# A change to a kernel

A Trainium2 kernel in raw Bass. Each change is traced through the code before it is run; then its result is given, and at the end why.

## The inputs

From the reference program:

~~~python
D_MODEL = 2048
BATCH = 1
SEQ = 256
DEPTH = 2
N_MIXERS = 2
NORM_EPS = 1e-6
ATT_HEADS = 16
ATT_HEAD_DIM = D_MODEL // ATT_HEADS
ATT_WIDTH = ATT_HEADS * ATT_HEAD_DIM
MOBA_BLOCK = 256
MOBA_TOPK = 3
MOBA_QCHUNK = 16
ROPE_THETA = 10000.0
MLSTM_HEADS = 8
MLSTM_V_WIDTH = 2 * D_MODEL
MLSTM_V_DIM = MLSTM_V_WIDTH // MLSTM_HEADS
MLSTM_QK_DIM = MLSTM_V_DIM // 2
MLSTM_QK_WIDTH = MLSTM_HEADS * MLSTM_QK_DIM
MLSTM_CONV = 4
MLSTM_CHUNK = 64
MLSTM_IN_WIDTH = 2 * MLSTM_QK_WIDTH + 3 * MLSTM_V_WIDTH + 2 * MLSTM_HEADS
kernel_name = "hybrid_moba_mlstm_adaln"
_drawn_inputs = setup_inputs
def setup_inputs(seed: int = 0) -> dict:
    key = jax.random.key(seed)
    ks = jax.random.split(key, 16)
    d = D_MODEL
    n_att = (DEPTH + 1) // 2
    n_ml = DEPTH // 2
    nrm = jax.random.normal
    x = nrm(ks[0], (BATCH, SEQ, d), jnp.float32)
    c = nrm(ks[1], (BATCH, d), jnp.float32)
    norm_w = 1.0 + 0.02 * nrm(ks[2], (DEPTH, d), jnp.float32)
    ada_w = nrm(ks[3], (DEPTH, d, 3 * d), jnp.float32) * d ** -0.5
    ada_b = 0.02 * nrm(ks[4], (DEPTH, 3 * d), jnp.float32)
    att_w_in = nrm(ks[5], (n_att, d, 4 * ATT_WIDTH), jnp.float32) * d ** -0.5
    att_q_norm = 1.0 + 0.02 * nrm(ks[6], (n_att, ATT_HEAD_DIM), jnp.float32)
    att_k_norm = 1.0 + 0.02 * nrm(ks[7], (n_att, ATT_HEAD_DIM), jnp.float32)
    att_w_out = nrm(ks[8], (n_att, ATT_WIDTH, d), jnp.float32) * ATT_WIDTH ** -0.5
    mlstm_w_in = nrm(ks[9], (n_ml, d, MLSTM_IN_WIDTH), jnp.float32) * d ** -0.5
    i_bias = 0.1 * nrm(ks[10], (n_ml, MLSTM_HEADS), jnp.float32)
    f_bias = 3.0 + 3.0 * jax.random.uniform(ks[11], (n_ml, MLSTM_HEADS), jnp.float32)
    mlstm_gate_b = jnp.concatenate([i_bias, f_bias], axis=-1)
    mlstm_conv_w = nrm(ks[12], (n_ml, MLSTM_CONV, 2 * MLSTM_QK_WIDTH), jnp.float32) * MLSTM_CONV ** -0.5
    mlstm_norm_w = 1.0 + 0.02 * nrm(ks[13], (n_ml, MLSTM_V_WIDTH), jnp.float32)
    mlstm_w_out = nrm(ks[14], (n_ml, MLSTM_V_WIDTH, d), jnp.float32) * MLSTM_V_WIDTH ** -0.5
    return {"x": x, "c": c, "norm_w": norm_w, "ada_w": ada_w, "ada_b": ada_b,
            "att_w_in": att_w_in, "att_q_norm": att_q_norm, "att_k_norm": att_k_norm,
            "att_w_out": att_w_out, "mlstm_w_in": mlstm_w_in, "mlstm_gate_b": mlstm_gate_b,
            "mlstm_conv_w": mlstm_conv_w, "mlstm_norm_w": mlstm_norm_w, "mlstm_w_out": mlstm_w_out}
def setup_inputs(seed=0):
    import zlib
    import numpy as np
    out = dict(_drawn_inputs(seed))
    spreads = {}
    factors = {'norm_w': 6.063, 'att_q_norm': 8.0, 'att_k_norm': 8.0, 'mlstm_norm_w': 8.0}
    for name, (base, spread) in spreads.items():
        noise = np.random.default_rng([zlib.crc32(name.encode()), seed]).standard_normal(out[name].shape)
        drawn = base * np.exp(spread * noise) if base else spread * noise
        out[name] = __import__('jax').numpy.asarray(drawn.astype(out[name].dtype))
    for name, factor in factors.items():
        out[name] = (out[name] * factor).astype(out[name].dtype)
    return out
~~~

## The kernel

This version passes the check below. Parts that the changes do not touch are left out, as marked.

~~~python
from contextlib import ExitStack
import concourse.bass as bass
from concourse import mybir
ALU = mybir.AluOpType
ACT = mybir.ActivationFunctionType
AX = mybir.AxisListType
F32 = mybir.dt.float32
F32R = mybir.dt.float32r
BF16 = mybir.dt.bfloat16
P = 128
D = 2048
SEQ = 256
NT = SEQ // P
KT = D // P
EPS = 1e-6
H0, HD = 16, 128
G0 = 4
HG = H0 // G0
H1, DK, DV = 8, 256, 512
# ... lines 20 to 25 left out
NC = 512
KG = 2
UNIT = KT // KG
BODY = 5 * UNIT
HEAD = 4 * UNIT
LEAD = 5
ADA_SLOTS = 4
ADA_START = 8
CHUNKS = D // NC
Q_, K_, V_, Z_, O_ = range(5)
# ... lines 36 to 49 left out
LAST0 = GROUP0[G0 - 1] + BODY
# ... lines 51 to 57 left out
NG0 = len(ORDER0)
# ... lines 59 to 66 left out
def build(nc, x, c, norm_w, ada_w, ada_b, att_w_in, att_q_norm, att_k_norm, att_w_out,
# ... lines 68 to 75 left out
    out_v = out[0].rearrange("(t p) n -> p t n", p=P)
    ctx = ExitStack()
    with ctx:
        def sb(name, shape, dt=F32):
            return ctx.enter_context(nc.sbuf_tensor(name, shape, dt))
        raw = sb("raw", [P, LEAD, KG * NC])
        w_hi = sb("w_hi", [P, LEAD, KG * NC], F32R)
        w_lo = sb("w_lo", [P, LEAD, KG * NC], F32R)
# ... lines 84 to 87 left out
        y_hi = sb("y_hi", [P, 4, SEQ], F32R)
        y_lo = sb("y_lo", [P, 4, SEQ], F32R)
        stream = sb("stream", [P, NT, D])
        ada_raw = sb("ada_raw", [P, ADA_SLOTS, 2, NC])
        ada_acc = sb("ada_acc", [P, 2, 2, NC])
        ada_bias = sb("ada_bias", [P, 2, NC])
        gate = sb("gate", [P, D])
# ... lines 95 to 191 left out
        y_hi_last, y_lo_last = h_hi[:, 0:4, :], h_lo[:, 0:4, :]
        scaled = ada_raw[:, 0]
        ada_slot = [ada_raw[:, i] for i in range(ADA_SLOTS)] + [ada_more[:, i] for i in range(2)] + [
# ... lines 195 to 200 left out
        both = [ctx.enter_context(nc.psum_tensor(f"proj{a}", [P, NT, NC], F32)) for a in range(2)]
        mixes = [ctx.enter_context(nc.psum_tensor(f"mix{a}", [P, 2, NC], F32)) for a in range(2)]
        proj = [[both[a][:, t, :] for t in range(NT)] for a in range(2)]
        mix = [mixes[i // 2][:, i % 2, :] for i in range(4)]
        def sem(name):
            return ctx.enter_context(nc.semaphore(name))
        consts_in, rows_in, norms_in, gates_in = (sem(n) for n in (
            "consts_in", "rows_in", "norms_in", "gates_in"))
        x_in, x_again, ones_set, rows_turned = (sem(n) for n in (
            "x_in", "x_again", "ones_set", "rows_turned"))
        cond_ready, rows_out, masks_ready, rope_table = (sem(n) for n in (
            "cond_ready", "rows_out", "masks_ready", "rope_table"))
        pad_zeroed, half_set, hi_ready, lo_ready = (sem(n) for n in (
            "pad_zeroed", "half_set", "hi_ready", "lo_ready"))
        granule_used, ada_tile, ada_bias_in, ada_summed = (sem(n) for n in (
            "granule_used", "ada_tile", "ada_bias_in", "ada_summed"))
        gate_out, mod_out, bias_zeroed, in_evac = (sem(n) for n in (
            "gate_out", "mod_out", "bias_zeroed", "in_evac"))
        out_part, out_evac, xsq_ready, xss_ready = (sem(n) for n in (
            "out_part", "out_evac", "xsq_ready", "xss_ready"))
        xrs_step, xn_act, xn_dve, ht_done = (sem(n) for n in (
            "xrs_step", "xn_act", "xn_dve", "ht_done"))
        h_act, h_ready, rope_part, rope_done = (sem(n) for n in (
            "h_act", "h_ready", "rope_part", "rope_done"))
        qk_rs_step, qkt_done, qkT_ready, s0_done = (sem(n) for n in (
            "qk_rs_step", "qkt_done", "qkT_ready", "s0_done"))
        max_step, p0_ready, inv0_ready, pt0_done = (sem(n) for n in (
            "max_step", "p0_ready", "inv0_ready", "pt0_done"))
        pT0_ready, pv0_done, y_done, yt_done = (sem(n) for n in (
            "pT0_ready", "pv0_done", "y_done", "yt_done"))
        y_hi_ready, y_lo_ready, gate_hi_ready, gate_lo_ready = (sem(n) for n in (
            "y_hi_ready", "y_lo_ready", "gate_hi_ready", "gate_lo_ready"))
        gates_done, g_step, g_act, gate_zeroed = (sem(n) for n in (
            "gates_done", "g_step", "g_act", "gate_zeroed"))
        row_step, a_stored, a_in, bc_masked = (sem(n) for n in (
            "row_step", "a_stored", "a_in", "bc_masked"))
        m_done, mask_step = (sem(n) for n in ("m_done", "mask_step"))
        neg_m_ready, floor_ready, conv_step, qk1_ready = (sem(n) for n in (
            "neg_m_ready", "floor_ready", "conv_step", "qk1_ready"))
        s1_done, d1_ready, p1_ready, den_step = (sem(n) for n in (
            "s1_done", "d1_ready", "p1_ready", "den_step"))
        pt1_done, pT1_ready, pv1_done, sq1_ready = (sem(n) for n in (
# ... lines 243 to 248 stand in the diff
            "xnT_act", "z_copied", "z_added", "z_ready", "xsq_dve", "h_full_ready", "x1_sum"))
        qk_turned, qk_padded = (sem(n) for n in ("qk_turned", "qk_padded"))
        v1_hi_ready, pT1_hi_ready = (sem(n) for n in ("v1_hi_ready", "pT1_hi_ready"))
        c_in, conv_turned, norm_turned = (sem(n) for n in ("c_in", "conv_turned", "norm_turned"))
        raw_in = [ctx.enter_context(nc.semaphore(f"raw_in{i}")) for i in range(LEAD)]
        ada_in = [ctx.enter_context(nc.semaphore(f"ada_in{i}")) for i in range(ADA_START)]
        def wait(eng, sem, value):
            if not isinstance(value, int) or value > 0:
                eng.wait_ge(sem, value)
        def number(it, c):
            return it * BODY + c
        def two_loads(n):
            later = n - NG0 - HEAD
            return NG0 <= n < NG0 + UNIT or 0 <= later < (H1 - 1) * BODY and later % BODY < UNIT
        def fills(it, c):
            if isinstance(it, int):
                it, c = 0, number(it, c)
            same = range(c % LEAD, c + 1, LEAD)
            body = range(NG0 + HEAD, NG0 + HEAD + UNIT)
            return it * (BODY // LEAD + sum(n % LEAD == c % LEAD for n in body)) + sum(1 + two_loads(n) for n in same)
        MOD, GATE = 0, 1
# ... lines 270 to 274 left out
        Z_COPIES = ((0, 3), (1, 6), (2, 9), (3, 13))
# ... lines 276 to 281 left out
        def takes0():
            at = {}
            spans = ((-LEAD, 14, KT), (9, 2, 5), (11, 10, 11), (21, 2, 5), (23, 13, 11), (40, 103, 6 * KT))
# ... lines 285 to 287 left out
                    at.setdefault(first + a * places // count, []).append(n)
                    n += 1
            return at
        TAKES0 = takes0()
        def ada_at(count, span):
            at = {}
# ... lines 294 to 300 stand in the diff
        def late0(g):
            return 1 if g == 1 else 0
        def pair0(u, g, r):
            if u == O_:
                a = r // 2 + (g == 0)
            elif g == 0 and u < V_:
                a = u
            elif g == 0 and u == V_:
                return mixes[0]
            elif in_parts(u, g):
                if r < 6 and not (g == 1 and u == Z_ and r >= 4) or (u, g) == (Z_, 0):
                    return mixes[1]
                a = (u, g) == (Z_, 2)
            else:
                a = u + (g < 3)
            return both[a % 2]
        def load_raw(sp, it, c, src):
            wait(sp, lo_ready, number(it, c) - LEAD + 1)
            sp.dma_start(raw[:, c % LEAD, :].rearrange("p (t n) -> p t n", t=KG), src
                         ).then_inc(raw_in[c % LEAD], 16)
        def load0(sp, c):
            u, g, r = ORDER0[c]
            if u == O_:
                load_out(sp, w_out0, g, 0, c, r)
            else:
                load_raw(sp, 0, c, w_in0[:, KG * r:KG * r + KG, u * D + g * NC:u * D + (g + 1) * NC])
        def load_in1(sp, h, it, c, i):
            u, t0 = i // UNIT, KG * (i % UNIT)
            if u == 0:
                wait(sp, lo_ready, number(it, c) - LEAD + 1)
                dst = raw[:, c % LEAD, :].rearrange("p (t j n) -> p t j n", t=KG, j=2)
                for j in range(2):
                    sp.dma_start(dst[:, :, j, :], w_in1[:, t0:t0 + KG, bass.ds(h * DK + j * QK1, DK)]
                                 ).then_inc(raw_in[c % LEAD], 16)
            else:
                load_raw(sp, it, c, w_in1[:, t0:t0 + KG, bass.ds(2 * QK1 + (u - 1) * VW1 + h * DV, NC)])
        def load_out(sp, w, g, it, c, q):
            t0 = KG * (q % 2)
            load_raw(sp, it, c, w[:, bass.ds(g * 4 + t0, KG), (q // 2) * NC:(q // 2 + 1) * NC])
# ... lines 340 to 345 left out
        def load_ada(sp, n):
# ... lines 347 to 350 left out
            cols = [slice(0, 2), slice(b * NC, (b + 1) * NC)] if kind == MOD else \
                [slice(2, 3), slice(b * 2 * NC, (b + 1) * 2 * NC)]
            if n % KT == 0:
                wait(sp, ada_tile, n - KT + 1)
                bias = ada_bias[0:1] if kind == MOD else ada_bias[0:1].rearrange("p s n -> p (s n)")
                sp.dma_start(bias, ada_rows[layer:layer + 1, cols[0], cols[1]]).then_inc(ada_bias_in, 16)
# ... lines 357 to 360 left out
            sp.dma_start(dst, ada[layer][:, n % KT, cols[0], cols[1]]).then_inc(ada_in[slot_of(n)], 16)
        def sp_group1(sp, it, at={}):
            for i in range(BODY):
                if i < HEAD:
                    load_in1(sp, it + 1, it, NG0 + HEAD + i, i)
                else:
                    load_out(sp, w_out1, it, it, NG0 + HEAD + i, i - HEAD)
                for a in at.get(i - LEAD, []):
                    load_ada(sp, ADA_GATE1 + KT + a)
        def sp_program(sp):
# ... lines 371 to 374 left out
            for n in range(KT):
# ... lines 376 to 379 left out
                for q in X_AFTER.get(n, []):
                    sp.dma_start(stream[:, :, q * NC:(q + 1) * NC], x_v[:, :, q * NC:(q + 1) * NC]).then_inc(x_in, 16)
            sp.wait_ge(conv_turned, 1)
            for i in range(-LEAD, NG0 - LEAD):
                load0(sp, i + LEAD)
# ... lines 385 to 397 left out
                if i == X_AGAIN:
                    sp.wait_ge(ada_tile, ADA_GATE1)
                    for q in range(CHUNKS):
                        sp.dma_start(ada_raw[:, q], x_v[:, :, q * NC:(q + 1) * NC]).then_inc(x_again, 16)
            for i in range(HEAD):
                load_in1(sp, 0, 0, NG0 + i, i)
                for a in AT_GATE1[0].get(i - LEAD, []):
                    if a == 0:
                        sp.wait_ge(x1_chunk, CHUNKS)
                    load_ada(sp, ADA_GATE1 + a)
            sp_group1(sp, 0, AT_GATE1[1])
            with sp.Fori(1, H1 - 2) as it:
                sp_group1(sp, it)
            sp_group1(sp, H1 - 2)
# ... lines 412 to 422 stand in the diff
            act.activation(w_hi[:, c % LEAD, :], raw[:, c % LEAD, :], ACT.Copy).then_inc(hi_ready, 1)
# ... lines 424 to 429 stand in the diff
                act.activation(xn[:, t, q * NC:(q + 1) * NC], stream[:, t, q * NC:(q + 1) * NC],
                               ACT.Square, scale=float(D) ** -0.5, accum_out=xsq[:, t, q:q + 1]
                               ).then_inc(xsq_ready, 1)
        def norm_act(act, layer):
            act.wait_ge(xrs_step, layer + 1)
            for q in range(CHUNKS):
# ... lines 436 to 438 left out
                act.activation(xn[:, 0, q * NC:(q + 1) * NC], stream[:, 0, q * NC:(q + 1) * NC],
# ... lines 440 to 448 left out
        def h_make(act, layer, q):
            act.wait_ge(mod_out, q // 2 + 1 if layer == 0 else 2 * CHUNKS)
            if layer:
                act.wait_ge(ht_done, UNIT + q + 1)
            else:
                act.wait_ge(xnT_act, q + 1)
            wait(act, h_ready, UNIT * layer + q - 1)
# ... lines 456 to 466 left out
        def z_copy(act, j, c):
            act.wait_ge(granule_used, c + 1)
            act.activation(parts[j], mixes[1][:], ACT.Copy).then_inc(z_copied, 1)
# ... lines 470 to 476 left out
        def qk_evac(act, g, u, c):
            act.wait_ge(granule_used, c + 1)
            ps = pair0(u, g, UNIT - 1)
            act.activation(qk_in[:, u].rearrange("p t h d -> p t (h d)"), ps[:], ACT.Copy)
            wait(act, in_evac, in0(g, u) - 1)
            for t in range(NT):
                for h in range(HG):
                    i = (u * NT + t) * HG + h
                    op = act.activation(dump0[:, t, h], ps[:, t, h * HD:(h + 1) * HD],
                                        ACT.Square, accum_out=qk_ss[:, i:i + 1])
            op.then_inc(in_evac, 1)
        def vz_evac(act, g, u, c, dst, func=ACT.Copy):
            act.wait_ge(granule_used, c + 1)
            act.activation(dst, pair0(u, g, UNIT - 1)[:], func).then_inc(in_evac, 1)
        def copy_evac(act, u, end, dst, func=ACT.Copy):
            act.wait_ge(granule_used, end)
            act.activation(dst, both[u % 2][:], func).then_inc(in_evac, 1)
# ... lines 494 to 512 left out
        def y_hi_act(act, n, scales=None, y_hi=y_hi[:]):
            act.wait_ge(yt_done, n + 1)
            if scales is None:
                op = act.activation(y_hi.rearrange("p (a f) s -> p a (f s)", a=2), mixes[1][:], ACT.Copy)
# ... lines 517 to 521 left out
        def gate_evac(act, bank, b):
            act.wait_ge(gate_summed, b + 1)
            act.activation(gate[:, (b % CHUNKS) * NC:(b % CHUNKS + 1) * NC], mix[bank][:], ACT.Copy
                           ).then_inc(gate_out, 1)
        def qk_copy(act, h, end):
            act.wait_ge(granule_used, end)
            act.activation(qk_tok, both[0][:], ACT.Copy).then_inc(in_evac, 1)
# ... lines 529 to 548 left out
        def v1_evac(act, h, end):
            act.wait_ge(granule_used, end)
            act.activation(v1_hi[:], both[1][:], ACT.Copy).then_inc(v1_hi_ready, 1)
# ... lines 552 to 556 left out
        def act_group1(act, h, it, base):
            def end(u):
                return number(it, base + UNIT * (u + 1))
            return {7: [lambda: qk_copy(act, h, end(0))],
# ... lines 561 to 563 left out
                    15: [lambda: v1_evac(act, h, end(1))],
                    18: [lambda: pT1_evac(act, h)],
                    20: [lambda: squares1(act, h)],
                    23: [lambda: copy_evac(act, 2, end(2), o1, ACT.Sigmoid)],
                    31: [lambda: copy_evac(act, 3, end(3), z1, ACT.Silu)]}
        def run(eng, prepare, it, base, n, tasks, start=0, first={}):
            for i in range(start, n):
                for task in first.get(i, []):
                    task()
                prepare(eng, it, base + i + LEAD)
                for task in tasks.get(i, []):
                    task()
        def merged(*tables):
            out = {}
            for t in tables:
                for i, tasks in t.items():
                    out.setdefault(i, []).extend(tasks)
            return out
        def gate_tasks(fn, places, b0):
            return {p: [lambda j=j, bank=bank: fn(bank, b0 + j)] for j, (p, bank) in enumerate(places)}
        def act_program(act):
# ... lines 585 to 589 left out
            for q in range(CHUNKS):
                squares(act, 0, q)
            norm_act(act, 0)
            for q in range(UNIT):
                xnT_evac(act, q)
            layer0 = merged(
                {-5: [lambda: h_make(act, 0, 0)], -4: [lambda: h_make(act, 0, 1)]},
                {i: [lambda b=b: h_make(act, 0, 2 * b), lambda b=b: h_make(act, 0, 2 * b + 1)]
                 for i, b in SUM_AFTER.items()},
# ... lines 599 to 602 left out
                *[{GROUP0[g] + 7: [lambda g=g: q_evac(act, g, GROUP0[g] + 7)],
                   GROUP0[g] + 15: [lambda g=g: qk_evac(act, g, 1, GROUP0[g] + 15)],
                   GROUP0[g] + late0(g) + 20: [lambda g=g: qkT_evac(act, g)],
                   GROUP0[g] + late0(g) + 23: ([] if g == 1 else [lambda g=g: vz_evac(act, g, V_, GROUP0[g] + 23, v0)])
                   + [lambda g=g: exp0(act, g)],
                   GROUP0[g] + late0(g) + 27: [lambda g=g: pT0_evac(act, g)]} for g in range(1, G0)],
# ... lines 609 to 618 stand in the diff
            run(act, hi, 0, NG0, HEAD, merged(
                {8: [lambda: gates_evac(act), lambda: gates_log(act)], 12: [lambda: floor_exp(act)]},
                act_group1(act, 0, 0, NG0),
                gate_tasks(lambda bank, b: gate_evac(act, bank, b), SUM_GATE1, CHUNKS)))
            run(act, hi, 0, NG0 + HEAD, BODY, merged(
                {1: [lambda: y_hi_act(act, G0, 0)]}, act_group1(act, 1, 0, NG0 + HEAD),
                gate_tasks(lambda bank, b: gate_evac(act, bank, b), SUM_GATE1, CHUNKS + 2)))
            with act.Fori(1, H1 - 2) as it:
                run(act, hi, it, NG0 + HEAD, BODY, merged(
                    {1: [lambda: y_hi_act(act, it + G0, it)]}, act_group1(act, it + 1, it, NG0 + HEAD)))
            it = H1 - 2
            run(act, hi, it, NG0 + HEAD, BODY, merged(
                {1: [lambda: y_hi_act(act, it + G0, it)],
                 34: [lambda: y_hi_act(act, G0 + H1 - 1, H1 - 1, y_hi_last)]},
                act_group1(act, H1 - 1, it, NG0 + HEAD)))
            run(act, hi, 0, NG0 + HEAD + (H1 - 1) * BODY, UNIT - LEAD, {})
        def lo(dve, it, c):
            dve.wait_ge(hi_ready, number(it, c) + 1)
            dve.tensor_tensor(w_lo[:, c % LEAD, :], raw[:, c % LEAD, :], w_hi[:, c % LEAD, :].bitcast(F32),
                              ALU.subtract).then_inc(lo_ready, 1)
        def take_ada(dve, n):
# ... lines 640 to 652 left out
            dve.scalar_tensor_tensor(out=sum_, in0=w, scalar=cond[:, t:t + 1], in1=other,
                                     op0=ALU.mult, op1=ALU.add).then_inc(ada_tile, 1)
        def mod_evac(dve, bank, k, layer, b):
            dve.wait_ge(ada_summed, k + 1)
            at = slice(b * 4 + layer * KT, b * 4 + layer * KT + 4)
            dve.tensor_copy(shift_flat[:, at], mix[bank][:, 0:4])
            dve.scalar_tensor_tensor(out=scale_flat[:, at], in0=mix[bank][:, 4:8], scalar=1.0, in1=norm_c[:, at],
                                     op0=ALU.add, op1=ALU.mult).then_inc(mod_out, 1)
        def z_add(dve, j, c, sem_, value):
            dve.wait_ge(granule_used, c + 1)
            dve.wait_ge(sem_, value)
            dve.tensor_tensor(parts[j], pair0(*ORDER0[c])[:], parts[j], ALU.add).then_inc(z_added, 1)
        def norm_sum(dve, layer):
# ... lines 666 to 669 left out
            dve.tensor_reduce(xss, xsq, AX.X, ALU.add).then_inc(xss_ready, 1)
        def norm_scale(dve, layer):
            dve.wait_ge(xrs_step, layer + 1)
            for q in range(CHUNKS):
# ... lines 674 to 676 left out
                dve.tensor_scalar(xn[:, 1, q * NC:(q + 1) * NC], stream[:, 1, q * NC:(q + 1) * NC],
                                  xrs[:, 1:2], None, ALU.mult).then_inc(xn_dve, 1)
        def h_rest(dve, layer, q):
            if by_both(layer, q):
                if layer:
                    dve.wait_ge(ht_done, UNIT + q + 1)
# ... lines 683 to 685 left out
                for k in range(2):
# ... lines 687 to 690 left out
                    op = dve.tensor_scalar(h_full[:, q % 2, k * SEQ:(k + 1) * SEQ], src,
                                           scale_c[:, layer, kt:kt + 1], shift_c[:, layer, kt:kt + 1], ALU.mult, ALU.add)
# ... lines 693 to 698 left out
        def rope_tables(dve):
            dve.wait_ge(norms_in, 48)
            half = HD // 2
            for i in range(2):
                for t in range(NT):
                    dve.tensor_tensor(rope_a[:, i, t, :], trig[:, 0, t, :], qk_norm[:, i, :], ALU.mult)
# ... lines 705 to 708 left out
        def rope(dve, g, u):
# ... lines 710 to 717 left out
            dve.tensor_tensor(dst, src, a.to_broadcast([P, NT, HG, HD]), ALU.mult)
            dve.tensor_tensor(swapped[:, :, :, 0:half], src[:, :, :, half:HD],
                              b[:, :, :, 0:half].to_broadcast([P, NT, HG, half]), ALU.mult)
            op = dve.tensor_tensor(swapped[:, :, :, half:HD], src[:, :, :, 0:half],
                                   b[:, :, :, half:HD].to_broadcast([P, NT, HG, half]), ALU.mult)
# ... lines 723 to 725 left out
            op = dve.tensor_tensor(dst.rearrange(flat), dst.rearrange(flat), swapped.rearrange(flat), ALU.add)
            if u == 1:
# ... lines 728 to 731 left out
                op = dve.tensor_tensor(dst.rearrange("p t h d -> p (t h) d"), dst.rearrange("p t h d -> p (t h) d"),
                                       rs, ALU.mult)
            op.then_inc(rope_done, 1)
        def max0(dve, g):
# ... lines 736 to 740 left out
            dve.tensor_scalar(q_scale, qk_rs[:, 0:8], SCALE0, None, ALU.mult).then_inc(max_step, 1)
            dve.wait_ge(max_step, 2 * g + 1)
            dve.scalar_tensor_tensor(out=neg_max, in0=row_max, scalar=-1.0, in1=q_scale,
                                     op0=ALU.mult, op1=ALU.mult).then_inc(max_step, 1)
# ... lines 745 to 747 left out
        def y0_out(dve, g):
# ... lines 749 to 754 left out
            for t in range(NT):
                for h in range(HG):
                    i = t * HG + h
                    op = dve.scalar_tensor_tensor(out=y0[:, t, h * HD:(h + 1) * HD], in0=mix[t][:, h * HD:(h + 1) * HD],
                                                  scalar=inv_sum[:, i:i + 1],
                                                  in1=z0[g][:, t, h * HD:(h + 1) * HD], op0=ALU.mult,
                                                  op1=ALU.mult)
            op.then_inc(y_done, 1)
        def y_lo_dve(dve, n, scales=None, y_hi=y_hi[:], y_lo=y_lo[:]):
            dve.wait_ge(y_hi_ready, n + 1)
            if scales is None:
                halves = "p (a f) s -> p a (f s)"
                op = dve.tensor_tensor(y_lo.rearrange(halves, a=2), mixes[1][:],
                                       y_hi.rearrange(halves, a=2).bitcast(F32), ALU.subtract)
            else:
                for f in range(4):
                    src = mix[2 + f // 2][:, (f % 2) * SEQ:(f % 2 + 1) * SEQ]
                    op = dve.scalar_tensor_tensor(out=y_lo[:, f, :], in0=src, scalar=vnorm_c[:, bass.ds(scales * 4 + f, 1)],
                                                  in1=y_hi[:, f, :].bitcast(F32), op0=ALU.mult, op1=ALU.subtract)
            op.then_inc(y_lo_ready, 1)
        def gate_both(q):
            return gate[:, q * NC:(q + 1) * NC].rearrange("p (o n) -> p o n", o=1).to_broadcast([P, NT, NC])
        def out_evac0(dve, o, q, c):
            dve.wait_ge(granule_used, c + 1)
            dve.wait_ge(out_evac, o * CHUNKS + (q + 2))
            x_q = stream[:, :, q * NC:(q + 1) * NC]
            dve.tensor_tensor(x_q, pair0(O_, o, 2 * q)[:], x_q, ALU.add).then_inc(out_evac, 1)
        def out_evac1(dve, o, q, end):
            dve.wait_ge(granule_used, end)
            dve.wait_ge(out_evac, o * CHUNKS + (q + 2))
            dve.tensor_tensor(scaled, both[q % 2][:], gate_both(q), ALU.mult).then_inc(out_part, 1)
            dve.wait_ge(out_part, (o - G0) * CHUNKS + (q + 1))
            x_q = stream[:, :, q * NC:(q + 1) * NC]
            dve.tensor_tensor(x_q, scaled, x_q, ALU.add).then_inc(out_evac, 1)
        def x1_base(dve, q):
            dve.wait_ge(out_evac, 2 + CHUNKS * (G0 - 2) + q + 1)
            dve.wait_ge(gate_out, q + 1)
            dve.wait_ge(x_again, 16 * CHUNKS)
            x_q = stream[:, :, q * NC:(q + 1) * NC]
            dve.tensor_tensor(x_q, x_q, gate_both(q), ALU.mult).then_inc(x1_step, 1)
            dve.wait_ge(x1_step, q + 1)
            dve.tensor_tensor(x_q, x_q, ada_raw[:, q], ALU.add).then_inc(x1_sum, 1)
        def layer0_end(dve, q, c):
            dve.wait_ge(granule_used, c + 1)
            dve.wait_ge(x1_sum, q + 1)
            last = ada_raw[:, q]
            dve.tensor_tensor(last, pair0(O_, G0 - 1, 2 * q)[:], gate_both(q), ALU.mult).then_inc(out_evac, 1)
# ... lines 802 to 807 stand in the diff
            x_t = stream[:, 1, q * NC:(q + 1) * NC]
            dve.scalar_tensor_tensor(out=xn[:, 1, q * NC:(q + 1) * NC], in0=x_t, scalar=1.0 / D, in1=x_t,
                                     op0=ALU.mult, op1=ALU.mult, accum_out=xsq[:, 1, q:q + 1]).then_inc(xsq_dve, 1)
        def conv(dve, h, tap):
            if tap == 0:
                dve.wait_ge(qk_padded, h + 1)
            for j in range(4):
                w = conv_flat[:, bass.ds(h * (2 * TAPS) + ((j // 2) * (QK1 // P) + j % 2) * TAPS + tap, 1)]
                src = qk_pad[:, j, tap:tap + SEQ]
                if tap == 0:
                    op = dve.tensor_scalar(cv[:, j, :], src, w, None, ALU.mult)
                else:
                    dve.wait_ge(conv_step, h * 16 + (4 * tap + j - 3))
                    op = dve.scalar_tensor_tensor(out=cv[:, j, :], in0=src, scalar=w, in1=cv[:, j, :],
                                                  op0=ALU.mult, op1=ALU.add)
                op.then_inc(conv_step, 1)
        def p1_out(dve, h):
            dve.wait_ge(s1_done, h + 1)
            dve.wait_ge(d1_ready, h + 1)
            for t in range(NT):
                a, b = (0, P) if t == 0 else (P, 3 * P)
                op = dve.scalar_tensor_tensor(out=p1[:, a:b], in0=mix[0][:, a:b], scalar=SCALE1, in1=decay[:, a:b],
                                              op0=ALU.mult, op1=ALU.mult, accum_out=den1[:, t:t + 1])
            op.then_inc(p1_ready, 1)
            dve.wait_ge(p1_ready, h + 1)
            dve.scalar_tensor_tensor(out=inv1, in0=den1, scalar=-1.0, in1=den1, op0=ALU.mult, op1=ALU.max
# ... lines 834 to 842 left out
        def v1_rest(dve, h):
            dve.wait_ge(v1_hi_ready, h + 1)
            dve.tensor_tensor(v1_lo[:], both[1][:], v1_hi[:].bitcast(F32), ALU.subtract).then_inc(in_evac, 1)
# ... lines 846 to 848 left out
        def y1_part(dve, h):
            dve.wait_ge(coef_step, 6 * h + 6)
            dve.wait_ge(in_evac, 4 * h + (IN0 + 3))
            for t in range(NT):
                op = dve.scalar_tensor_tensor(out=y1[:, t, :], in0=mix[2 + t][:], scalar=coef1[:, t:t + 1],
                                              in1=o1[:, t, :], op0=ALU.mult, op1=ALU.mult)
            op.then_inc(y_part, 1)
        def y1_out(dve, h):
            dve.wait_ge(y_part, h + 1)
            dve.wait_ge(in_evac, 4 * h + (IN0 + 4))
            for t in range(NT):
                op = dve.tensor_tensor(y1[:, t, :], y1[:, t, :], z1[:, t, :], ALU.mult)
# ... lines 861 to 894 left out
        def gates_a(dve):
            dve.wait_ge(g_act, 1)
            dve.scalar_tensor_tensor(out=e_row, in0=f_row, scalar=-1.0, in1=f_row, op0=ALU.mult, op1=ALU.min
                                     ).then_inc(g_step, 1)
        def gates_rows(dve):
# ... lines 900 to 903 left out
            dve.tensor_tensor_scan(out=cum_f, data0=log_f, data1=log_f, initial=0.0, op0=ALU.add, op1=ALU.min
# ... lines 905 to 911 left out
            dve.tensor_tensor(m_tot, cum_f, m_row, ALU.add).then_inc(row_step, 1)
        def bc_mask(dve):
            dve.wait_ge(a_in, 16)
            below = const[:, C_MASK:C_MASK + P].rearrange("p (o n) -> p o n", o=1).to_broadcast([P, H1, P])
            dve.tensor_tensor(a_bc[:, :, 0:P], a_bc[:, :, P:2 * P], below, ALU.add)
            dve.tensor_tensor(a_bc[:, :, 2 * P:3 * P], a_bc[:, :, 2 * P:3 * P], below, ALU.add).then_inc(bc_masked, 1)
        def dve_group1(dve, h, y_at):
            return merged({9 + tap: [lambda tap=tap: conv(dve, h, tap)] for tap in range(TAPS)},
                          {15: [lambda: p1_out(dve, h), lambda: v1_rest(dve, h)],
                           18: [lambda: pT1_rest(dve, h)], 25: [lambda: y1_part(dve, h)], y_at: [lambda: y1_out(dve, h)]})
        def dve_program(dve):
# ... lines 923 to 935 left out
            outs = [GROUP0[g + 1] - UNIT for g in (1, 2)] + [LAST0 - UNIT]
            layer0 = merged(
                {-5: [lambda: mod_evac(dve, 3, 0, 0, 0), lambda: h_rest(dve, 0, 0)]},
                {i: [lambda b=b: mod_evac(dve, 3, b, 0, b)] for i, b in SUM_AFTER.items()},
# ... lines 940 to 947 left out
                {GROUP0[1] + 35: [lambda: y_lo_dve(dve, 1)], GROUP0[2] + 34: [lambda: y_lo_dve(dve, 2)],
                 GROUP0[3] + 34: [lambda: y_lo_dve(dve, 3, None, y_hi_last, y_lo_last)]},
                {i + 1: [lambda k=k: mod_evac(dve, 3, k, 1, k - 4)] for i, k in SUM_MOD1.items()},
                {i: [lambda n=n: take_ada(dve, n) for n in ns] for i, ns in TAKES0.items()},
                {-4: [lambda: h_rest(dve, 0, 1)]},
                {i: [lambda q=q: x1_base(dve, q)] for q, i in enumerate((147, 148, 150, 152))})
            sums = merged(
                *[{i + 1: [lambda b=b: h_rest(dve, 0, 2 * b)], i + 2: [lambda b=b: h_rest(dve, 0, 2 * b + 1)]}
                  for i, b in SUM_AFTER.items()],
                {args[1]: [lambda args=args: z_add(dve, *args)] for args in Z_ADDS},
                {first + 2 * q + 1: [lambda o=o, q=q, first=first: out_evac0(dve, o, q, first + 2 * q + 1)]
# ... lines 959 to 965 stand in the diff
            norm_sum(dve, 1)
            norm_scale(dve, 1)
            for q in range(4, UNIT):
                h_rest(dve, 1, q)
                if q < 7:
                    lo(dve, 0, NG0 + q - 2)
            dve.wait_ge(pad_zeroed, 1)
            run(dve, lo, 0, NG0, HEAD, merged(
                {8: [lambda: gates_a(dve)], 9: [lambda: gates_rows(dve)], 13: [lambda: bc_mask(dve)]},
                dve_group1(dve, 0, 31),
                {i: [lambda a=a: take_ada(dve, ADA_GATE1 + a) for a in g] for i, g in AT_GATE1[0].items()}))
            def evacs1(it):
                return {HEAD + 2 * q + 1: [lambda q=q: out_evac1(dve, it + G0, q, number(it, NG0 + HEAD + HEAD + 2 * q + 2))]
                        for q in range(CHUNKS)}
            run(dve, lo, 0, NG0 + HEAD, BODY, merged(
                {1: [lambda: y_lo_dve(dve, G0, 0)], HEAD: [lambda: dve.wait_ge(gate_out, 2 * CHUNKS)]},
                dve_group1(dve, 1, 32), evacs1(0),
                {i: [lambda a=a: take_ada(dve, ADA_GATE1 + KT + a) for a in g] for i, g in AT_GATE1[1].items()}))
            with dve.Fori(1, H1 - 2) as it:
                run(dve, lo, it, NG0 + HEAD, BODY, merged(
                    {1: [lambda: y_lo_dve(dve, it + G0, it)]}, dve_group1(dve, it + 1, 32), evacs1(it)))
            it = H1 - 2
            run(dve, lo, it, NG0 + HEAD, BODY, merged(
                {1: [lambda: y_lo_dve(dve, it + G0, it)],
                 34: [lambda: y_lo_dve(dve, G0 + H1 - 1, H1 - 1, y_hi_last, y_lo_last)]},
                dve_group1(dve, it + 1, 32), evacs1(it)))
            base = NG0 + HEAD + (H1 - 1) * BODY
# ... lines 993 to 999 stand in the diff
            pool.memset(ones[:], 1.0).then_inc(ones_set, 1)
            pool.memset(gate_hi[:].bitcast(F32), 0.0).then_inc(gate_zeroed, 1)
            pool.memset(gate_lo[:].bitcast(F32), 0.0).then_inc(gate_zeroed, 1)
            pool.memset(eps_c[:], EPS)
            pool.memset(per_hd[:], 1.0 / HD)
# ... lines 1005 to 1013 left out
            pool.memset(stream[:, 0, :], 0.0)
            pool.memset(stream[:, 1, :], 0.0).then_inc(out_evac, 2)
            pool.wait_ge(out_evac, 2)
            pool.sem_inc(stream_zeroed, 1)
            for g in range(G0):
                pool.wait_ge(in_evac, in0(g, 1))
                pool.tensor_tensor(qk_rs, qk_ss, per_hd[:], ALU.mult).then_inc(qk_rs_step, 1)
                pool.wait_ge(qk_rs_step, 3 * g + 1)
                pool.tensor_tensor(qk_rs, qk_rs, eps_c[:], ALU.add).then_inc(qk_rs_step, 1)
# ... lines 1023 to 1032 left out
            with pool.Fori(0, H1) as h:
                pool.wait_ge(sq1_ready, h + 1)
                pool.wait_ge(den_step, 3 * h + 3)
                pool.tensor_tensor(t1, inv1, inv1, ALU.mult).then_inc(coef_step, 1)
                for n, (operand, op) in enumerate(((ss1, ALU.mult), (per_dv[:], ALU.mult),
                                                   (eps_c[:, 0:NT], ALU.add), (neg_half[:, 0:NT], ALU.pow))):
# ... lines 1039 to 1041 left out
                pool.tensor_tensor(coef1, t1, inv1, ALU.mult).then_inc(coef_step, 1)
        def slot(w, c, k):
            return w[:, c % LEAD, k * NC:(k + 1) * NC]
        def three(pe, out_, a_hi, a_lo, b_hi, b_lo, start, stop, **kw):
            pe.matmul(out_, a_hi, b_hi, start=start, stop=False, **kw)
            pe.matmul(out_, a_hi, b_lo, start=False, stop=False, **kw)
            return pe.matmul(out_, a_lo, b_hi, start=False, stop=stop, **kw)
        def unit_wait(pe, n, u, o):
            wait(pe, in_evac, n - 1)
            if u < 2:
                pe.wait_ge(out_evac, o * CHUNKS + (1 + u))
        def granule0(pe, c):
            u, g, r = ORDER0[c]
            pe.wait_ge(lo_ready, c + 1)
            ps = pair0(u, g, r)
            if in_parts(u, g):
                first, last = ORDER0[c - 1][:2] != (u, g), ORDER0[c + 1][:2] != (u, g)
            else:
                first, last = r == 0, r == UNIT - 1
            for k in range(KG):
                kt = KG * r + k
                for t in range(NT):
                    a, b = h_hi[:, kt, t * P:(t + 1) * P], h_lo[:, kt, t * P:(t + 1) * P]
                    op = three(pe, ps[:, t, :], a, b, slot(w_hi, c, k), slot(w_lo, c, k),
                               first and k == 0, last and k == KG - 1)
            op.then_inc(granule_used, 1)
        def claim0(pe, c):
# ... lines 1069 to 1077 left out
            elif u == O_:
                if r % 2 == 0:
                    if r >= 4 or g == G0 - 1:
                        pe.wait_ge(out_evac, g * CHUNKS + r // 2 + 1)
                    elif g == G0 - 2:
# ... lines 1083 to 1085 left out
            elif r == 0:
                if u >= V_:
                    pe.wait_ge(in_evac, in0(g, u - 2))
                elif g == 1:
                    pe.wait_ge(z_added, 8 + u)
                else:
                    pe.wait_ge(out_evac, (g - 1) * CHUNKS + 1 + u)
        def granule_in(pe, it, c, u, r, banks=None):
            pe.wait_ge(lo_ready, number(it, c) + 1)
            for k in range(KG):
                kt = KG * r + k
                for t in range(NT):
                    a, b = h_hi[:, kt, t * P:(t + 1) * P], h_lo[:, kt, t * P:(t + 1) * P]
# ... lines 1099 to 1104 stand in the diff
            if q == 0:
                pe.wait_ge(y_lo_ready, o + 1)
            if ps is None:
                ps = both[j % 2]
                if q % 2 == 0:
                    if j < 2 and n is not None:
                        pe.wait_ge(in_evac, n - 1 + j)
                    else:
                        pe.wait_ge(out_evac, o * CHUNKS + (j + 1))
            for k in range(KG):
                f = KG * (q % 2) + k
                for t in range(NT):
                    a, b = y_hi[:, f, t * P:(t + 1) * P], y_lo[:, f, t * P:(t + 1) * P]
                    op = three(pe, ps[:, t, :], a, b, slot(w_hi, c, k), slot(w_lo, c, k), f == 0, f == 3)
            op.then_inc(granule_used, 1)
# ... lines 1120 to 1231 left out
        def scores1(pe, h):
# ... lines 1233 to 1239 left out
            for a, b, q in ((0, P, slice(0, P)), (P, 3 * P, slice(P, SEQ))):
# ... lines 1241 to 1248 left out
        def pv1(pe, h):
# ... lines 1250 to 1252 left out
            for i, (bank, t, start, stop) in enumerate(((2, 0, True, True), (3, 0, True, False), (3, 1, False, True))):
                w = slice(i * P, (i + 1) * P)
                op = three(pe, mix[bank][:], pT1_hi[:, w], pT1_lo[:, w], v1_hi[:, t, :], v1_lo[:, t, :], start, stop)
# ... lines 1256 to 1259 left out
        def pe_segment(pe, it, base, group, o, tasks, out_too, before=None):
            for i in range(BODY if out_too else HEAD):
                u, r = i // UNIT, i % UNIT
# ... lines 1263 to 1266 left out
                if u == 4:
                    granule_out(pe, o, it, base + i, r, group * 4 + (IN0 + 4))
                else:
                    granule_in(pe, it, base + i, u, r)
                for task in tasks.get(i, []):
                    task()
        def pe_program(pe):
# ... lines 1274 to 1280 left out
            for q in range(UNIT):
# ... lines 1282 to 1284 left out
            pe.wait_ge(xnT_act, UNIT)
# ... lines 1286 to 1288 left out
            layer0 = merged(
                {i: [lambda i=i, k=k: sum_behind(pe, *sum_free[i], mod_sum, 3, k, k % 2)]
                 for i, k in (SUM_AFTER | SUM_MOD1).items()},
# ... lines 1292 to 1295 left out
                   GROUP0[g] + late0(g) + 27: [lambda g=g: turn_p0(pe, g)],
                   GROUP0[g] + late0(g) + 31: [lambda g=g: pv0(pe, g)]}
                  for g, free_ in ((1, (mod_out, 5)), (2, (mod_out, 7)), (3, (gate_out, 2)))],
                {GROUP0[1] + 35: [lambda: turn_y(pe, 1, y0, 6)], GROUP0[2] + 34: [lambda: turn_y(pe, 2, y0, 8)],
                 GROUP0[3] + 34: [lambda: turn_y(pe, 3, y0)]},
                gate_tasks(lambda bank, b: sum_behind(pe, *free[b], gate_sum, bank, b), SUM_GATE0, 0))
# ... lines 1302 to 1308 stand in the diff
                    granule0(pe, i)
                for task in layer0.get(i, []):
                    task()
            pe.wait_ge(gate_out, CHUNKS)
            def rest_of_h(i):
                if 0 < i < 5:
                    turn_x(pe, 1, i + 3)
                pe.wait_ge(h_ready, UNIT + i + 1)
# ... lines 1317 to 1319 left out
            pe_segment(pe, 0, NG0, 0, G0, merged(
# ... lines 1321 to 1324 left out
            pe_segment(pe, 0, NG0 + HEAD, 1, G0, merged(
                {1: [lambda: turn_y(pe, G0, y1)]}, pe_group1(pe, 1),
                gate_tasks(lambda bank, b: sum_behind(pe, *free[b - CHUNKS], gate_sum, bank, b),
                           SUM_GATE1, CHUNKS + 2)), True)
            pe.wait_ge(gate_out, 2 * CHUNKS)
            with pe.Fori(1, H1 - 2) as it:
                pe_segment(pe, it, NG0 + HEAD, it + 1, it + G0, merged(
                    {1: [lambda: turn_y(pe, it + G0, y1)]}, pe_group1(pe, it + 1)), True)
            it = H1 - 2
# ... lines 1334 to 1342 stand in the diff
            sp_program(sp)
        @block.scalar
        def _(act):
            act_program(act)
        @block.vector
        def _(dve):
# ... lines 1349 to 1357 left out
def _constants():
# ... lines 1359 to 1368 left out
    for t in range(NT):
        rows = slice(t * P, (t + 1) * P)
# ... lines 1371 to 1373 left out
def kernel(**inputs):
# ... lines 1375 to 1380 left out
    args = [nc.dram_tensor(n, a.shape, mybir.dt.from_np(a.dtype), kind="ExternalInput").ap()
            for n, a in arrays.items()]
# ... lines 1383 to 1386 left out
~~~

## The check

Each version is built for the chip and then run in the instruction-level simulator with its race detector on. The run must end, and the outputs must be finite and agree with the reference within bounds. A version can fail by a data race, a semaphore race, a deadlock, NaN or inf, wrong values, a read of memory that it has not written, or a refusal by the build. The simulator fills memory that was never written with NaN and refuses most reads of bytes that still belong to an earlier tile.

## Change 1, to the kernel above

~~~diff
--- before.py
+++ after.py
@@ -243,6 +243,7 @@
             "pt1_done", "pT1_ready", "pv1_done", "sq1_ready"))
         coef_step, y_part, x1_step, x1_chunk = (sem(n) for n in (
             "coef_step", "y_part", "x1_step", "x1_chunk"))
+        tile_used, tile_part, tile_out = (sem(n) for n in ("tile_used", "tile_part", "tile_out"))
         stored, stream_zeroed, gate_summed = (sem(n) for n in (
             "stored", "stream_zeroed", "gate_summed"))
         xnT_act, z_copied, z_added, z_ready, xsq_dve, h_full_ready, x1_sum = (sem(n) for n in (
@@ -294,7 +295,7 @@
             for a in range(count):
                 at.setdefault(a * span // count, []).append(a)
             return at
-        AT_GATE1 = [{11 + a: [a] for a in range(KT)}, ada_at(KT, 25)]
+        AT_GATE1 = [{15 + p: tiles for p, tiles in ada_at(KT, 12).items()}, ada_at(KT, 25)]
         SUM_GATE1 = [(28, 0), (29, 1)]
         def in0(g, u):
             return (0, 3, 5, 8)[g] + u + 1
@@ -412,11 +413,16 @@
             base = NG0 + HEAD + (H1 - 1) * BODY
             for q in range(UNIT):
                 load_out(sp, w_out1, H1 - 1, 0, base + q, q)
-            for q in range(CHUNKS):
+            for q in range(CHUNKS - 1):
                 sp.wait_ge(out_evac, 2 + CHUNKS * (G0 + H1 - 1) + q + 1)
                 sp.dma_start(out_v[:, :, q * NC:(q + 1) * NC], stream[:, :, q * NC:(q + 1) * NC]
                              ).then_inc(stored, 16)
-            sp.wait_ge(stored, 16 * CHUNKS)
+            cols = slice((CHUNKS - 1) * NC, CHUNKS * NC)
+            sp.wait_ge(tile_out, 2)
+            sp.dma_start(out_v[:, 0, cols], stream[:, 0, cols]).then_inc(stored, 16)
+            sp.wait_ge(out_evac, 2 + CHUNKS * (G0 + H1))
+            sp.dma_start(out_v[:, 1, cols], stream[:, 1, cols]).then_inc(stored, 16)
+            sp.wait_ge(stored, 16 * (CHUNKS + 1))
         def hi(act, it, c):
             act.wait_ge(raw_in[c % LEAD], fills(it, c) * 16)
             wait(act, granule_used, number(it, c) - LEAD + 1)
@@ -424,6 +430,8 @@
         def squares(act, layer, q):
             if layer == 0:
                 act.wait_ge(x_in, 16 * CHUNKS)
+            elif q == CHUNKS - 1:
+                act.wait_ge(tile_out, 1)
             else:
                 act.wait_ge(x1_chunk, q + 1)
             for t in range(1 if layer and q == CHUNKS - 1 else NT):
@@ -609,10 +617,11 @@
                 {GROUP0[1] + 35: [lambda: y_hi_act(act, 1)], GROUP0[2] + 34: [lambda: y_hi_act(act, 2)],
                  GROUP0[3] + 31: [lambda: vz_evac(act, 3, Z_, GROUP0[3] + 31, z0[3], ACT.Silu)],
                  GROUP0[3] + 34: [lambda: y_hi_act(act, 3, None, y_hi_last)]},
-                {LAST0 + 2 * q + 3: [lambda q=q: squares(act, 1, q)] for q in range(CHUNKS - 1)},
+                {LAST0 + 2 * q + 3: [lambda q=q: squares(act, 1, q)] for q in range(CHUNKS - 2)},
                 gate_tasks(lambda bank, b: gate_evac(act, bank, b), SUM_GATE0, 0))
-            run(act, hi, 0, 0, NG0, layer0, -LEAD, {i: [lambda j=j, i=i: z_copy(act, j, i)] for j, i in Z_COPIES})
-            squares(act, 1, CHUNKS - 1)
+            run(act, hi, 0, 0, NG0, layer0, -LEAD, merged(
+                {i: [lambda j=j, i=i: z_copy(act, j, i)] for j, i in Z_COPIES},
+                {NG0 - 1: [lambda q=q: squares(act, 1, q) for q in (CHUNKS - 2, CHUNKS - 1)]}))
             norm_act(act, 1)
             for q in range(4, UNIT):
                 h_make(act, 1, q)
@@ -802,6 +811,32 @@
             dve.wait_ge(out_evac, 2 + CHUNKS * (G0 - 1) + q + 1)
             x_q = stream[:, :, q * NC:(q + 1) * NC]
             dve.tensor_tensor(x_q, last, x_q, ALU.add).then_inc(x1_chunk, 1)
+        def layer0_end_by_tile(dve, c):
+            q = CHUNKS - 1
+            cols = slice(q * NC, (q + 1) * NC)
+            dve.wait_ge(x1_sum, q + 1)
+            dve.wait_ge(tile_used, 1)
+            dve.tensor_tensor(ada_raw[:, q, 0], pair0(O_, G0 - 1, 2 * q)[:, 0, :], gate[:, cols], ALU.mult
+                              ).then_inc(tile_part, 1)
+            dve.wait_ge(tile_part, 1)
+            dve.tensor_tensor(stream[:, 0, cols], ada_raw[:, q, 0], stream[:, 0, cols], ALU.add).then_inc(tile_out, 1)
+            dve.wait_ge(granule_used, c + 1)
+            dve.tensor_tensor(ada_raw[:, q, 1], pair0(O_, G0 - 1, 2 * q)[:, 1, :], gate[:, cols], ALU.mult
+                              ).then_inc(out_evac, 1)
+            dve.wait_ge(out_evac, 2 + CHUNKS * (G0 - 1) + q + 1)
+            dve.tensor_tensor(stream[:, 1, cols], ada_raw[:, q, 1], stream[:, 1, cols], ALU.add).then_inc(x1_chunk, 1)
+        def out_end_by_tile(dve, o, end):
+            q = CHUNKS - 1
+            cols = slice(q * NC, (q + 1) * NC)
+            dve.wait_ge(out_evac, o * CHUNKS + (q + 2))
+            dve.wait_ge(tile_used, 2)
+            dve.tensor_tensor(scaled[:, 0, :], both[q % 2][:, 0, :], gate[:, cols], ALU.mult).then_inc(tile_part, 1)
+            dve.wait_ge(tile_part, 2)
+            dve.tensor_tensor(stream[:, 0, cols], scaled[:, 0, :], stream[:, 0, cols], ALU.add).then_inc(tile_out, 1)
+            dve.wait_ge(granule_used, end)
+            dve.tensor_tensor(scaled[:, 1, :], both[q % 2][:, 1, :], gate[:, cols], ALU.mult).then_inc(out_part, 1)
+            dve.wait_ge(out_part, (o - G0) * CHUNKS + (q + 1))
+            dve.tensor_tensor(stream[:, 1, cols], scaled[:, 1, :], stream[:, 1, cols], ALU.add).then_inc(out_evac, 1)
         def square_last(dve):
             q = CHUNKS - 1
             dve.wait_ge(x1_chunk, CHUNKS)
@@ -959,7 +994,10 @@
                  for o, first in enumerate(outs) for q in range(CHUNKS)})
             run(dve, lo, 0, 0, NG0 - LEAD, layer0, -LEAD, sums)
             for q in range(CHUNKS):
-                layer0_end(dve, q, LAST0 + 2 * q + 1)
+                if q < CHUNKS - 1:
+                    layer0_end(dve, q, LAST0 + 2 * q + 1)
+                else:
+                    layer0_end_by_tile(dve, LAST0 + 2 * q + 1)
                 if q in (1, 2):
                     lo(dve, 0, NG0 + q - 1)
             square_last(dve)
@@ -993,7 +1031,9 @@
             for i in range(UNIT):
                 if i < UNIT - LEAD:
                     lo(dve, 0, base + i + LEAD)
-                if i % 2:
+                if i == UNIT - 1:
+                    out_end_by_tile(dve, G0 + H1 - 1, base + i + 1)
+                elif i % 2:
                     out_evac1(dve, G0 + H1 - 1, i // 2, base + i + 1)
         def gpsimd_program(pool):
             pool.memset(ada_bias[:], 0.0).then_inc(bias_zeroed, 1)
@@ -1099,6 +1139,13 @@
                     op = three(pe, (banks or proj[u % 2])[t][:], a, b, slot(w_hi, c, k), slot(w_lo, c, k),
                                kt == 0, kt == KT - 1)
             op.then_inc(granule_used, 1)
+        def granule_by_tile(pe, o, it, c, y_hi, y_lo, ps):
+            pe.wait_ge(lo_ready, number(it, c) + 1)
+            for t in range(NT):
+                for f in (2, 3):
+                    a, b = y_hi[:, f, t * P:(t + 1) * P], y_lo[:, f, t * P:(t + 1) * P]
+                    op = three(pe, ps[:, t, :], a, b, slot(w_hi, c, f - 2), slot(w_lo, c, f - 2), False, f == 3)
+                op.then_inc((tile_used, granule_used)[t], 1)
         def granule_out(pe, o, it, c, q, n=None, y_hi=y_hi, y_lo=y_lo, ps=None):
             j = q // 2
             pe.wait_ge(lo_ready, number(it, c) + 1)
@@ -1302,7 +1349,9 @@
             for i in range(NG0):
                 claim0(pe, i)
                 u, g, r = ORDER0[i]
-                if u == O_:
+                if i == NG0 - 1:
+                    granule_by_tile(pe, g, 0, i, y_hi_last, y_lo_last, pair0(u, g, r))
+                elif u == O_:
                     last = {"y_hi": y_hi_last, "y_lo": y_lo_last} if g == G0 - 1 else {}
                     granule_out(pe, g, 0, i, r, ps=pair0(u, g, r), **last)
                 else:
@@ -1334,9 +1383,10 @@
             pe_segment(pe, it, NG0 + HEAD, it + 1, it + G0, merged(
                 {1: [lambda: turn_y(pe, it + G0, y1)], 34: [lambda: turn_y(pe, G0 + H1 - 1, y1)]},
                 pe_group1(pe, it + 1)), True)
-            for q in range(UNIT):
-                granule_out(pe, G0 + H1 - 1, 0, NG0 + HEAD + (H1 - 1) * BODY + q, q, None,
-                            y_hi_last, y_lo_last)
+            base = NG0 + HEAD + (H1 - 1) * BODY
+            for q in range(UNIT - 1):
+                granule_out(pe, G0 + H1 - 1, 0, base + q, q, None, y_hi_last, y_lo_last)
+            granule_by_tile(pe, G0 + H1 - 1, 0, base + UNIT - 1, y_hi_last, y_lo_last, both[(CHUNKS - 1) % 2])
         block = ctx.enter_context(nc.Block())
         @block.sync
         def _(sp):
~~~

### Trace

1. Hunks in order.
- Semaphores `tile_used`, `tile_part`, `tile_out` are added.
- `AT_GATE1[0]` changes from places 11..26 to `15 + a*12//16`.
- SP's final stores: three chunk stores, then two tile stores of chunk 3.
- `squares`: for layer 1, q=3 waits `tile_out` 1 instead of `x1_chunk` 4.
- ACT: the squares of q=2 and q=3 move into the `first` table at place NG0-1, before `hi`.
- DVE: `layer0_end_by_tile` and `out_end_by_tile` are new, touching `ada_raw[:, 3]`/`scaled`, `stream`, `gate`, `both[1]`.
- DVE program: the two helpers replace the q=3 calls.
- PE: `granule_by_tile` is new and is used for granule NG0-1 and for the last granule of the kernel.

2. Places. `ada_at(16, 12)` gives a=0,1 at 0; a=2 at 1; a=3 at 2; a=4,5 at 3; a=8,9 at 6; a=12,13 at 9; a=14 at 10; a=15 at 11. Keys are 15..26, all 16 tiles, rising. SP iterates `range(HEAD)` and looks up `i - LEAD`, so its largest key is 26, which is the last one present. DVE runs places 0..31. No tile is dropped, and the PE sums at 28 and 29 still follow place 26.

3. Can SP block on an ada slot while DVE needs raw data behind it? At key p, SP has already issued raw granule p+5 (`load_in1` stands before the ada loop). DVE at place p needs `lo` of p+5 and then takes the tiles of p. An older tile that must free a slot has a key no larger than p, so DVE can reach its take. For a=0 SP waits `x1_chunk` 4 at i=20, after `load_in1(20)`, which already needs `lo_ready` NG0+16; DVE reaches that only after the layer 0 end. No cycle appears. The slot wait, `slot_of` and part of `take_ada` are left out, so the pairs at one place rest on unseen waits; `TAKES0` already puts 16 tiles in 14 places, so pairs occur there too.

4. Arithmetic of `granule_by_tile`. The replaced call had q=7, so `f = KG * (q % 2) + k` gave f=2,3 with slots k=0,1. The new code uses f in (2, 3) and slot f-2. Start was `f == 0`, false for both; stop was `f == 3`. The new arguments are `False, f == 3`. Only the t and f nesting is swapped, and each tile has its own bank, so each bank's sum keeps its order. The q==0 wait on `y_lo_ready` and the q%2==0 bank wait do not apply to q=7. `claim0` still runs before granule NG0-1.

5. Banks. Is DVE reading a bank that PE is writing? `both[a]` is [128, 2, 512] fp32, two 2 KiB banks; the four such tensors fill the 16 KiB, so tile 0 and tile 1 sit in separate banks. PE writes `ps[:, 1, :]` while DVE reads `[:, 0, :]`. The Trainium skill's PSUM page makes a collision a matter of bank and quadrant, so different banks are clean. Layer 0: `pair0(O_, 3, 7)` gives a=3, `both[1]`; DVE's `pair0(O_, 3, 6)` gives 3 as well. Kernel end: PE uses `both[3 % 2]` and DVE `both[q % 2]`, q=3, the same.

6. Is the tile 0 signal complete? `op.then_inc((tile_used, granule_used)[t], 1)` sits after the f loop, on the `a_lo`-by-`b_hi` matmul of f=3. The TensorE page states that matmuls complete in program order, so all earlier writes of tile 0, granule 6's included, are in. `granule_used` still rises once per granule, at t=1, after all weight reads; `hi` may then reuse the slot.

7. DVE at the layer 0 end. `x1_sum` 4 covers x1_base's last write of stream and its read of `ada_raw[:, 3]`; gate was awaited by `x1_base` (`gate_out` 4). Then `tile_used` 1, multiply, `tile_part` 1, add, `tile_out` 1: the read-after-write of `ada_raw[:, 3, 0]` has its semaphore. Tile 1: `granule_used` NG0, multiply raises `out_evac` to 18, wait 2+12+4=18, add raises `x1_chunk` to 4. Operands are 2-D [128, 512]; each multiply has one PSUM input.

8. Who relies on `out_evac` 18 or `x1_chunk` 4 for tile 0? PE's unit u=1 in layer 1 takes `both[1]` at 16+2=18. The tile 0 multiply has finished by then, because DVE passed `tile_part` 1 before issuing tile 1. SP's `x1_chunk` 4 guards overwriting `ada_raw`; the tile 0 add reads `ada_raw[:, 3, 0]` and precedes on the strict FIFO DVE. The passing code rests on that completion order in `mod_evac`, where only the second op carries `mod_out` for both writes. `square_last` reads tile 1 only.

9. ACT. At place NG0-1, `hi` has been done up to NG0+3. DVE before `layer0_end_by_tile` needs `lo` of NG0 and NG0+1, both available. So squares q=2 (`x1_chunk` 3) and q=3 (`tile_out` 1) can be met: `tile_used` 1 needs only granule NG0-1, whose `lo` was done in DVE's run. `hi(NG0+4)` follows, waiting `granule_used` NG0. DVE wants it at h_rest q=6, after `norm_sum`, which needs the squares already issued. No cycle. Increments of `xsq_ready` remain 2+2+2+1.

10. Does squares q=3 race with the tile 1 add? `range(1 if layer and q == CHUNKS - 1 else NT)` gives t=0 alone: it reads `stream[:, 0]`, and writes `xn[:, 0]` and `xsq[:, 0, 3]`. DVE is on index 1 of each. PE's last granule reads `y_hi_last`, `y_lo_last` and weights. Any alias of xn is in unseen lines. `norm_act` reads `stream[:, 0]` of chunk 3 after ACT itself passed `tile_out` 1.

11. Kernel end, o=11. `out_evac` wait 44+5=49 = 2+44+3: the q=2 add has finished reading `scaled`. `tile_used` 2, multiply, `tile_part` 2, add, `tile_out` 2. Then `granule_used` end, `out_part` 7*4+4=32, the 32nd increment of eight heads by four. The last add makes `out_evac` 50. The first-phase increments of 1 cannot meet the waits of 2.

12. SP. `tile_out` 2 precedes the tile 0 store, `out_evac` 2+4*12=50 the tile 1 store. Shapes match at [128, 512]. Three plus two stores give 80 = 16*(CHUNKS+1), awaited only in full. Each chunk of `out` is written once. DVE's tile 1 add and the tile 0 DMA touch separate bytes.

13. Names and counts. `merged` is defined before `act_program`; its tables hold lists of tasks. `base` in PE is assigned after the loops, as used. Three semaphores more leave the total, as far as printed, below the 256 on the core, of which some are reserved. The buffers do not grow.

14. Weighing: no fault was found. The riskiest new access is DVE's read of tile 0 of `both[1]` during PE's writes of tile 1, closed by the separate banks and `dve.wait_ge(tile_used, 1)`. Remaining doubt lies in the unseen ada slot waits and aliases. The forecast is a pass.

Verdict before the run: it passes the check (chance of passing: 88 in 100).

### Result

The version passed the check. It also gave the right result on a Trainium2 chip.

## Why change 1 passed

A near version deadlocked:

~~~text
DeadlockException: Deadlock detected!
simulate(): machine quiescent with 34 timeline(s) still parked — deadlock:
  core 0 I-10732: parked on SemWait { wait: SyncWait { sync_type: semaphore, id: 173, ant_name: Some("sq1_ready"), wait_mode: sem_ge_reg, wait_value: None, wait_reg: Some("Pool_tmp_5385") }, receive_overhead_ns: 8 }
  core 0 I-2396: parked on SemWait { wait: SyncWait { sync_type: semaphore, id: 183, ant_name: Some("gate_summed"), wait_mode: sem_ge_imm, wait_value: Some(5), wait_reg: None }, receive_overhead_ns: 8 }
[cut]
~~~

From that version to this one:

~~~diff
--- before.py
+++ after.py
@@ -296,5 +296,5 @@
                 at.setdefault(a * span // count, []).append(a)
             return at
-        AT_GATE1 = [{15 + p: tiles for p, tiles in ada_at(KT, 13).items()}, ada_at(KT, 25)]
+        AT_GATE1 = [{15 + p: tiles for p, tiles in ada_at(KT, 12).items()}, ada_at(KT, 25)]
         SUM_GATE1 = [(28, 0), (29, 1)]
         def in0(g, u):
~~~

The place that could break most easily is the last key of `AT_GATE1[0]`. SP reads that table only through `AT_GATE1[0].get(i - LEAD, [])` with `i` in `range(HEAD)`. HEAD is 32 and LEAD is 5, so the largest key it can reach is 26. DVE runs places up to 31 and reads the same table.

With `ada_at(KT, 12)` the last tile, a=15, falls at 15*12//16 = 11, which is key 26. It is loaded at i=31.

With `ada_at(KT, 13)` it falls at 15*13//16 = 12, which is key 27. SP never issues it, and `sp_group1(sp, 0, AT_GATE1[1])` reads the other table, whose loads start at `ADA_GATE1 + KT`. DVE still takes the tile at place 27 and most likely stops there; its exact wait is in left-out lines and the message is cut.

The message shows `gate_summed` at wait value 5. That is `gate_evac` with b = CHUNKS = 4, the first gate sum of this phase, placed at 28 behind all 16 tiles. Pool on `sq1_ready` is likely downstream.

The rule comes from the code: every key must be at most HEAD - 1 - LEAD.

The trace in hindsight. The forecast was right. Step 2 decided it: it formed the keys 15..26 and set them against SP's `i - LEAD`, whose largest value is 26. That is exactly the margin the near version breaks by one. Step 14 ranked the PSUM bank read as riskiest; it is sound, but the near run points to the table edge.

Recounted: `out_evac` 18, 49 and 50, `out_part` 32, `stored` 80, `lo_ready` NG0+16.

Step 3 rested partly on left-out lines (`slot_of`, the slot wait, `take_ada`), and step 10 on unseen aliases of `xn`. For this version the pass settles both doubts in the simulator, and the correct chip result agrees.

To carry over. When a placement table is respread and one engine reads it with a lead offset inside a bounded loop, compute the last key and compare it with the largest index each reader reaches; a key beyond the producer's reach is a load never issued that the consumer still waits for.
